# A change to a kernel

A Trainium2 kernel in raw Bass for eight cores. Each change is traced through the code before it is run; then its result is given, and at the end why.

## The inputs

From the reference program:

~~~python
D_MODEL = 1024
BATCH = 8
SEQ = 2048
DEPTH = 4
DEC_BATCH = 128
DEC_SEQ = 8
PAST_LEN = 16384
PAGE_SIZE = 128
E_MIX = 2 * D_MODEL
HEAD_DIM = 128
W_A = 6 * HEAD_DIM
W_B = 4 * HEAD_DIM
W_C = E_MIX - W_A - W_B
N_HEADS_A = W_A // HEAD_DIM
CHUNK = 128
POOL_WINDOWS = (2, 4, 8, 16)
N_POOL_GROUPS = len(POOL_WINDOWS)
POOL_GW = W_B // N_POOL_GROUPS
POOL_BUF = max(POOL_WINDOWS) - 1
CONV_W = 3
CONV_BUF = CONV_W - 1
EPS = 1e-6
IN_WIDTHS = (W_A, W_A, W_A, W_B, W_B, W_C, W_C, W_C, W_C)
IN_TOTAL = sum(IN_WIDTHS)
IN_SPLITS = tuple(int(s) for s in np.cumsum(IN_WIDTHS)[:-1])
kernel_name = "hymba_style_gmlp_pool_shortconv_decode_step"
def setup_inputs(seed: int = 0) -> dict:
    key = jax.random.key(seed)
    ks = jax.random.split(key, 16)
    f = jnp.float32
    nrm = lambda k, s: jax.random.normal(k, s, dtype=f)
    return {
        "x_prompt": nrm(ks[0], (BATCH, SEQ, D_MODEL)),
        "x_sample": nrm(ks[1], (DEC_BATCH, DEC_SEQ, D_MODEL)),
        "state_pool": nrm(ks[2], (DEPTH, DEC_BATCH, POOL_BUF, W_B)),
        "state_conv": nrm(ks[3], (DEPTH, DEC_BATCH, CONV_BUF, W_C)) * 0.5,
        "pre_norm_g": 1.0 + 0.05 * nrm(ks[4], (DEPTH, D_MODEL)),
        "w_in": nrm(ks[5], (DEPTH, D_MODEL, IN_TOTAL)) * D_MODEL ** -0.5,
        "v_norm_g": 1.0 + 0.05 * nrm(ks[6], (DEPTH, W_A)),
        "w_spatial": nrm(ks[7], (DEPTH, N_HEADS_A, CHUNK, CHUNK)) * CHUNK ** -0.5,
        "b_spatial": 1.0 + 0.1 * nrm(ks[8], (DEPTH, N_HEADS_A, CHUNK)),
        "w_pool_group": nrm(ks[9], (DEPTH, N_POOL_GROUPS, POOL_GW, POOL_GW)) * POOL_GW ** -0.5,
        "pool_scale": 1.0 + 0.1 * nrm(ks[10], (DEPTH, W_B)),
        "conv_w": nrm(ks[11], (DEPTH, CONV_W, W_C)) * CONV_W ** -0.5,
        "w_out": nrm(ks[12], (DEPTH, E_MIX, D_MODEL)) * E_MIX ** -0.5,
        "post_norm_g": 1.0 + 0.05 * nrm(ks[13], (DEPTH, D_MODEL)),
    }
~~~

## The kernel

This version passes the check below. Parts that the changes do not touch are left out, as marked.

~~~python
import numpy as np
from contextlib import ExitStack
import concourse.bass as bass
import concourse.mybir as mybir
from concourse.bass_utils import run_bass_kernel_spmd
F32 = mybir.dt.float32
BF16 = mybir.dt.bfloat16
AF = mybir.ActivationFunctionType
ALU = mybir.AluOpType
DEPTH = 4
D = 1024
SEQ = 2048
NCORE = 8
SB = 16
ST = 8
WA, WB, WC = 768, 512, 768
EIN = 6400
EPS = 1e-6
OFF_U, OFF_V, OFF_ZA, OFF_P, OFF_ZB, OFF_XC, OFF_BG, OFF_CG, OFF_ZC = (
    0, 768, 1536, 2304, 2816, 3328, 4096, 4864, 5632)
POOL_W = (2, 4, 8, 16)
GROUPS = [
# ... lines 23 to 26 left out
GT = 6
GTOK = GT * 128
NSLOT = 17
NSCR = 10
NX = 4
NHI = 3
NHO = 2
NT = 17
# ... lines 35 to 37 left out
PH = 16
# ... lines 39 to 46 left out
    icnt = np.zeros((128, 4, PH), np.float32)
# ... lines 48 to 51 left out
def _w_order():
    out = [(("p", gi), OFF_P + gi * 128, 128) for gi in range(4)]
    out += [("v0", OFF_V, 512), ("v1", OFF_V + 512, 256)]
    for h in range(6):
        out += [(("za", h), OFF_ZA + h * 128, 128), (("u", h), OFF_U + h * 128, 128)]
        if h < 4:
            out.append((("zb", h), OFF_ZB + h * 128, 128))
    for c in range(6):
        for n, o in (("zc", OFF_ZC), ("cg", OFF_CG), ("xc", OFF_XC), ("bg", OFF_BG)):
            out.append(((n, c), o + c * 128, 128))
    return out
W_ORDER = _w_order()
W_READ = []
# ... lines 65 to 70 left out
    def __init__(self):
        self.w = None
        self.r = {}
class Q:
    def __init__(self, h, sem, is_pe=False):
        self.h = h
        self.sem = sem
        self.count = 0
        self.waited = {}
        self.is_pe = is_pe
class DSem:
    def __init__(self, sem, shared=False):
        self.sem = sem
        self.count = 0
        if shared:
            SHARED[id(sem)] = self
SHARED = {}
def toks_of(rs):
    out = []
    for r in rs:
        if r.w is not None:
            out.append(r.w)
        out.extend(r.r.values())
    return out
def emit(q, fn, reads=(), writes=(), dsem=None, extra=()):
    deps = {}
    def add(tok):
        if tok is None:
            return
        s, v = tok
        k = id(s)
        if k in SHARED:
            v = SHARED[k].count
        if k not in deps or deps[k][1] < v:
            deps[k] = (s, v)
    for r in reads:
        add(r.w)
    for w in writes:
        add(w.w)
        for tok in w.r.values():
            add(tok)
    for tok in extra:
        add(tok)
    for k, (s, v) in deps.items():
        if q.is_pe and s is q.sem:
            continue
        if q.waited.get(k, 0) >= v:
            continue
        q.h.wait_ge(s, v)
        q.waited[k] = v
    ins = fn(q.h)
    if dsem is not None:
        dsem.count += 16
        ins.then_inc(dsem.sem, 16)
        tok = (dsem.sem, dsem.count)
    else:
        q.count += 1
        ins.then_inc(q.sem, 1)
        tok = (q.sem, q.count)
    for w in writes:
        w.w = tok
        w.r = {}
    for r in reads:
        k = id(tok[0])
        if k not in r.r or r.r[k][1] < tok[1]:
            r.r[k] = tok
    return tok
def build_nc():
    nc = bass.Bass("TRN2", target_bir_lowering=False)
    def din(name, shape):
        return nc.dram_tensor(name, list(shape), F32, kind="ExternalInput").ap()
    def dout(name, shape):
        return nc.dram_tensor(name, list(shape), F32, kind="ExternalOutput").ap()
# ... lines 144 to 160 left out
    icnt_d = din("icnt", [128, 4 * PH])
# ... lines 162 to 166 left out
    nsc_s = dout("nsc_s", [DEPTH, 128, 6 * 32])
    vs_o = dout("vs_o", [DEPTH, 128, WA])
    xd = nc.dram_tensor("xd", [NT, 128, D], F32).ap()
    hd = nc.dram_tensor("hd", [NT, 128, D], BF16).ap()
    with ExitStack() as es:
        E = es.enter_context
        def sb(name, shape, dt):
            return E(nc.sbuf_tensor("sb_" + name, list(shape), dt))
        PE = Q(nc.tensor, E(nc.semaphore("s_pe")), is_pe=True)
        ACT = Q(nc.scalar, E(nc.semaphore("s_act")))
        DVE = Q(nc.vector, E(nc.semaphore("s_dve")))
        POOL = Q(nc.gpsimd, E(nc.semaphore("s_pool")))
        SP = Q(nc.sync, E(nc.semaphore("s_sp")))
        all_dsems = []
        def mk_dsem(name, shared=False):
            d = DSem(E(nc.semaphore(name)), shared)
            all_dsems.append(d)
            return d
        ps = E(nc.psum_tensor("ps", [128, 4096], F32))
        bank_res = [Res() for _ in range(8)]
        cstb = sb("cstb", [128, 128], BF16)
        c32 = sb("c32", [128, C32_N, 128], F32)
        neghalf = sb("neghalf", [128, 1], F32)
        czero = sb("czero", [128, 2], F32)
        wmt = sb("wmt", [128, 6, 128], BF16)
        bdt = sb("bdt", [128, 6, 128], BF16)
        wpg = sb("wpg", [128, DEPTH * 4, 128], BF16)
        pscale = sb("pscale", [128, DEPTH * 4], F32)
        convw = sb("convw", [128, DEPTH * 6 * 3], F32)
        histc = sb("histc", [128, 6, 32], F32)
        scarry = sb("scarry", [128, 6, 32], F32)
        ccarry = sb("ccarry", [128, 6, 2], F32)
        pbs = sb("pbs", [128, 4, 23 * SB], F32)
        pbuf = sb("pbuf", [128, 4, PH + GTOK], F32)
        pw = sb("pw", [128, 2, PH + GTOK], F32)
        icnt = sb("icnt", [128, 4, PH], F32)
        stats = sb("stats", [128, 8], F32)
        pre_bc = sb("pre_bc", [128, D], F32)
        post_bc = sb("post_bc", [128, D], F32)
        vg_bc = sb("vg_bc", [128, WA], F32)
        b_bc = sb("b_bc", [128, 2, 768], F32)
        xs = sb("xs", [128, NX, D], F32)
        hout = sb("hout", [128, NHO, D], BF16)
        hT = sb("hT", [128, 8, GTOK], BF16)
        mix = sb("mix", [128, 16, GTOK], BF16)
        hin = mix[:, 12:16, :].rearrange("p k t -> p (k t)").rearrange("p (s d) -> p s d", s=NHI)
        vn = sb("vn", [128, GT, WA], BF16)
        wout = sb("wout", [128, 16, D], BF16)
        ring = sb("ring", [128, NSLOT * 1024], BF16)
        scr = sb("scr", [128, NSCR, 512], F32)
        R = {n: Res() for n in (
            "c32", "neghalf", "czero", "wmt", "bdt", "wpg", "pscale", "convw", "histc",
            "scarry", "ccarry", "icnt", "pre_bc", "post_bc", "vg_bc", "b_bc", "cid")}
        R_pbs = [Res() for _ in range(4)]
        R_pbuf = [Res() for _ in range(4)]
        R_pw = [Res(), Res()]
        R_xs = [Res() for _ in range(NX)]
        R_hin = [Res() for _ in range(NHI)]
        R_hout = [Res() for _ in range(NHO)]
        R_xd = [Res() for _ in range(NT)]
        R_hd = [Res() for _ in range(NT)]
        R_hT = [Res() for _ in range(GT)]
        R_mix = [[Res() for _ in range(2)] for _ in range(16)]
        R_vn = [Res() for _ in range(GT)]
        R_scr = [Res() for _ in range(NSCR)]
        R_stat = [Res() for _ in range(8)]
        R_wout = [Res() for _ in range(4)]
        d_setup = mk_dsem("d_setup", True)
        d_setup_sw = mk_dsem("d_setup_sw", True)
        d_cid = mk_dsem("d_cid")
        d_xs = [mk_dsem(f"d_xs{j}") for j in range(NX)]
        d_hT = [mk_dsem(f"d_hT{j}") for j in range(GT)]
        d_hout = [mk_dsem(f"d_hout{j}") for j in range(NHO)]
        d_par = {n: mk_dsem("d_" + n) for n in ("pre", "post", "vg", "b", "pbs", "histc")}
        d_pw = [mk_dsem(f"d_pw{j}") for j in range(2)]
        d_vs = mk_dsem("d_vs")
        d_nsp = mk_dsem("d_nsp", True)
        d_nsc = mk_dsem("d_nsc", True)
        d_wout = [mk_dsem(f"d_wout{i}") for i in range(4)]
        d_ring = [mk_dsem(f"d_r{i}") for i in range(16)]
        st_bank = [0]
        def alloc_banks(n=1):
            p = st_bank[0]
            if n == 2 and p % 2 == 1:
                p += 1
            if p + n > 8:
                p = 0
            st_bank[0] = p + n
            return p
        st_scr = [0]
        def alloc_scr(n=1):
            p = st_scr[0]
            if p + n > NSCR:
                p = 0
            st_scr[0] = p + n
            return p
        st_stat = [0]
        def alloc_stat():
            p = st_stat[0]
            st_stat[0] = (p + 1) % 8
            return p
        def bank(b, n=512):
            return ps[:, 512 * b:512 * b + n]
# ... lines 270 to 273 left out
        class WAlloc:
            pass
        def ring_try_alloc():
            if not pending:
                return False
            item = pending[0]
            n = item["slots"]
            pos = ring_state["pos"]
            if pos + n > NSLOT:
                if any(slot_owner[s] is not None for s in range(pos, NSLOT)):
                    return False
                pos = 0
            if any(slot_owner[s] is not None for s in range(pos, pos + n)):
                return False
            pending.pop(0)
            a = item["alloc"]
            a.slots = list(range(pos, pos + n))
            a.res = [slot_res[s] for s in a.slots]
            for s in a.slots:
                slot_owner[s] = a
            ring_state["pos"] = pos + n
            idx = ring_state["n"]
            ring_state["n"] += 1
            ds = d_ring[idx % 16]
            prev_tok = (ds.sem, ds.count) if ds.count > 0 else None
            ncols = item["ncols"]
            view = ring[:, pos * 1024:pos * 1024 + 8 * ncols].rearrange("p (k e) -> p k e", k=8)
            a.ap = view
            src = w_in[item["l"]][:, 8 * item["r0"]:8 * (item["r0"] + ncols)]
            flat = ring[:, pos * 1024:pos * 1024 + 8 * ncols]
            emit(POOL, lambda g: g.dma_start(out=flat, in_=src), writes=a.res, dsem=ds,
                 extra=[prev_tok] if prev_tok else [])
            return True
        def pump():
            while ring_try_alloc():
                pass
        def release(a):
            for s in a.slots:
                slot_owner[s] = None
            pump()
        def need(a):
            guard = 0
            while not hasattr(a, "slots"):
                assert ring_try_alloc(), "weight ring deadlock (increase NSLOT)"
                guard += 1
                assert guard < 100
            return a
        pass_list = [(g, l) for l in range(DEPTH) for g in range(len(GROUPS))]
        wsched = {}
        for (g, l) in pass_list:
            d = {}
            for name, r0, ncols in W_READ:
                a = WAlloc()
                pending.append({"alloc": a, "l": l, "r0": r0, "ncols": ncols, "slots": ncols // 128})
                d[name] = a
            wsched[(g, l)] = d
        def act(out, in_, func, reads, writes, scale=1.0, accum=None):
            kw = {}
            if accum is not None:
                kw["accum_out"] = accum
            return emit(ACT, lambda a: a.activation(out=out, in_=in_, func=func, scale=scale, **kw),
                        reads=reads, writes=writes)
        def dve_tt(out, in0, in1, op, reads, writes):
            return emit(DVE, lambda v: v.tensor_tensor(out=out, in0=in0, in1=in1, op=op),
                        reads=reads, writes=writes)
        def dve_stt(out, in0, scalar, in1, op0, op1, reads, writes):
            return emit(DVE, lambda v: v.scalar_tensor_tensor(out=out, in0=in0, scalar=scalar, in1=in1,
                                                              op0=op0, op1=op1),
                        reads=reads, writes=writes)
        def dve_copy(out, in_, reads, writes):
            return emit(DVE, lambda v: v.tensor_copy(out, in_), reads=reads, writes=writes)
        def rstd_from(si):
            col = stats[:, si:si + 1]
            emit(POOL, lambda g: g.tensor_scalar(out=col, in0=col, scalar1=EPS, scalar2=None, op0=ALU.add),
                 reads=[R_stat[si]], writes=[R_stat[si]])
            emit(POOL, lambda g: g.tensor_tensor(out=col, in0=col, in1=neghalf[:], op=ALU.pow),
                 reads=[R_stat[si], R["neghalf"]], writes=[R_stat[si]])
            return col
        st_rot = {"xs": 0, "hin": 0, "hout": 0}
        def rot(name, n):
            p = st_rot[name]
            st_rot[name] = (p + 1) % n
            return p
        def setup_loads():
            emit(SP, lambda s_: s_.dma_start(out=c32[:].rearrange("p a b -> p (a b)"), in_=cst32_d),
                 writes=[R["c32"]], dsem=d_setup)
            emit(SP, lambda s_: s_.dma_start(out=pscale[:], in_=pscale_d), writes=[R["pscale"]], dsem=d_setup)
            emit(SP, lambda s_: s_.dma_start(out=convw[:], in_=convw_d), writes=[R["convw"]], dsem=d_setup)
            emit(SP, lambda s_: s_.dma_start(out=icnt[:].rearrange("p a b -> p (a b)"), in_=icnt_d),
                 writes=[R["icnt"]], dsem=d_setup)
        def setup_pool():
            emit(POOL, lambda g_: g_.dma_start(out=cstb[:], in_=cstb_d), writes=[R["cid"]], dsem=d_cid)
            emit(POOL, lambda g_: g_.memset(neghalf[:], -0.5), writes=[R["neghalf"]])
            emit(POOL, lambda g_: g_.memset(czero[:], 0.0), writes=[R["czero"]])
            for gi in range(4):
                emit(DVE, lambda v_, gi=gi: v_.memset(pbuf[:, gi, 0:PH], 0.0), writes=[R_pbuf[gi]])
        def warm_up():
            act(stats[:, 0:1], czero[:, 0:1], AF.Square, reads=[R["czero"]], writes=[R_stat[0]])
            emit(DVE, lambda v_: v_.memset(mix[:, 0, 0:512], 0.0), writes=R_mix[0])
            fill_pe(24)
        def fill_pe(k):
            def fill(pe):
                for _ in range(k):
                    ins = pe.matmul(bank(7), lhsT=mix[:, 0, 0:128], rhs=mix[:, 0, 0:512], start=True, stop=True)
                return ins
            emit(PE, fill, reads=R_mix[0], writes=[bank_res[7]])
        def setup_wpg():
            emit(POOL, lambda g_: g_.dma_start(out=wpg[:], in_=w_pg.rearrange("l g d e -> d (l g) e")),
                 writes=[R["wpg"]], dsem=d_setup_sw)
        def stage_spatial(src, i):
            emit(SP, lambda q: q.dma_start(out=pw[:, i, 0:768], in_=src), writes=[R_pw[i]], dsem=d_pw[i])
        def mask_spatial(dst, dname, i, mask):
            dve_tt(dst[:], pw[:, i, 0:768].rearrange("p (a b) -> p a b", a=6),
                   c32[:, mask, :].unsqueeze(1).to_broadcast([128, 6, 128]), ALU.mult,
                   reads=[R_pw[i], R["c32"]], writes=[R[dname]])
        def load_sample_layer(l):
            emit(SP, lambda q: q.dma_start(out=pbs[:, :, 0:15 * SB],
                                           in_=sp_in[l].rearrange("p (g t) -> p g t", g=4)),
                 writes=R_pbs, dsem=d_par["pbs"])
            emit(SP, lambda q: q.dma_start(out=histc[:].rearrange("p c k -> p (c k)"), in_=sc_in[l]),
                 writes=[R["histc"]], dsem=d_par["histc"])
        def load_pre(l, q=SP):
            emit(q, lambda q: q.dma_start(out=pre_bc[:], in_=pre_g[l]), writes=[R["pre_bc"]], dsem=d_par["pre"])
        def load_post(l):
            emit(SP, lambda q: q.dma_start(out=post_bc[:], in_=post_g[l]), writes=[R["post_bc"]], dsem=d_par["post"])
        def load_vg(l):
            emit(SP, lambda q: q.dma_start(out=vg_bc[:], in_=v_g[l]), writes=[R["vg_bc"]], dsem=d_par["vg"])
        def load_b(l):
            emit(SP, lambda q: q.dma_start(out=b_bc[:].rearrange("p a b -> p (a b)"), in_=b_sp[l]),
                 writes=[R["b_bc"]], dsem=d_par["b"])
        def wout_piece(l, k):
            src = w_out[l].rearrange("p (k d) -> p k d", k=16)
            q4 = k // 4
            ex = toks_of([R_wout[q4]]) if k % 4 == 0 else []
            emit(POOL, lambda q: q.dma_start(out=wout[:, k, :], in_=src[:, k, :]), dsem=d_wout[q4], extra=ex)
            if k % 4 == 3:
                R_wout[q4].w = (d_wout[q4].sem, d_wout[q4].count)
                R_wout[q4].r = {}
        def load_x(l, t, q=SP):
            s = rot("xs", NX)
            if l == 0:
                src = x_s if t == 16 else x_p[t * 128:(t + 1) * 128, :]
                rd = []
            else:
                src = xd[t]
                rd = [R_xd[t]]
            emit(q, lambda q_: q_.dma_start(out=xs[:, s, :], in_=src), reads=rd, writes=[R_xs[s]], dsem=d_xs[s])
            return s
        def load_hT(j, t):
            emit(SP, lambda q: q.dma_start_transpose(out=hT[:, :, j * 128:(j + 1) * 128], in_=hd[t]),
                 reads=[R_hd[t]], writes=[R_hT[j]], dsem=d_hT[j])
        def norm_rows(s, dst, R_dst):
            si = alloc_stat()
            ju = alloc_scr()
            act(scr[:, ju, :].bitcast(BF16), xs[:, s, :], AF.Square, reads=[R_xs[s]],
                writes=[R_scr[ju], R_stat[si]], scale=float(D) ** -0.5, accum=stats[:, si:si + 1])
            rs = rstd_from(si)
            dve_stt(dst, xs[:, s, :], rs, pre_bc[:], ALU.mult, ALU.mult,
                    reads=[R_xs[s], R_stat[si], R["pre_bc"]], writes=[R_dst])
        def norm_to_hd(s, t):
            o = rot("hout", NHO)
            norm_rows(s, hout[:, o, :], R_hout[o])
            emit(SP, lambda q: q.dma_start(out=hd[t], in_=hout[:, o, :]), reads=[R_hout[o]], writes=[R_hd[t]],
                 dsem=d_hout[o])
        def t_job(j, s):
            b = alloc_banks()
            pb = bank(b).bitcast(BF16)
            def tr(pe):
                for k in range(8):
                    ins = pe.transpose(out=pb[:, k * 128:(k + 1) * 128], in_=hin[:, s, k * 128:(k + 1) * 128],
                                       identity=cstb[:])
                return ins
            emit(PE, tr, reads=[R_hin[s], R["cid"]], writes=[bank_res[b]])
            act(hT[:, :, j * 128:(j + 1) * 128], pb.rearrange("p (k t) -> p k t", k=8), AF.Copy,
                reads=[bank_res[b]], writes=[R_hT[j]])
        def v_job(g, l, j):
            tiles, sts = GROUPS[g]
            nt = len(tiles)
            t = tiles[j]
            W = wsched[(g, l)]
            is_s = (t == 16)
            b = alloc_banks(2)
            def vjob(pe):
                for (c0, n, bo) in ((0, 512, 0), (512, 256, 1)):
                    for k in range(8):
                        ins = pe.matmul(ps[:, 512 * (b + bo):512 * (b + bo) + n],
                                        lhsT=hT[:, k, j * 128:(j + 1) * 128],
                                        rhs=W[f"v{bo}"].ap[:, k, 0:n], start=(k == 0), stop=(k == 7))
                return ins
            emit(PE, vjob, reads=[R_hT[j]] + W["v0"].res + W["v1"].res, writes=[bank_res[b], bank_res[b + 1]])
            vps = ps[:, 512 * b:512 * b + WA]
            si = alloc_stat()
            ju = alloc_scr()
            act(scr[:, ju, :].bitcast(BF16)[:, 0:WA], vps, AF.Square, reads=[bank_res[b], bank_res[b + 1]],
                writes=[R_scr[ju], R_stat[si]], scale=float(WA) ** -0.5, accum=stats[:, si:si + 1])
            rs = rstd_from(si)
            if is_s:
                sv = alloc_scr(2)
                R_sv = [R_scr[sv], R_scr[sv + 1]]
                stg = scr[:, sv:sv + 2, :].rearrange("p a b -> p (a b)")[:, 0:WA]
            dve_stt(vn[:, j, :], vps, rs, vg_bc[:], ALU.mult, ALU.mult,
                    reads=[bank_res[b], bank_res[b + 1], R_stat[si], R["vg_bc"]], writes=[R_vn[j]])
            if is_s:
                dve_stt(stg, vps, rs, vg_bc[:], ALU.mult, ALU.mult,
                        reads=[bank_res[b], bank_res[b + 1], R_stat[si], R["vg_bc"]], writes=R_sv)
                emit(SP, lambda q: q.dma_start(out=vs_o[l], in_=stg), reads=R_sv, dsem=d_vs)
        def in_job(b, wa, sts_i):
            j0, n, _ = sts_i
            N = n * 128
            def f(pe):
                for k in range(8):
                    ins = pe.matmul(bank(b, N), lhsT=wa.ap[:, k, :], rhs=hT[:, k, j0 * 128:j0 * 128 + N],
                                    start=(k == 0), stop=(k == 7))
                return ins
            emit(PE, f, reads=[R_hT[j0 + jj] for jj in range(n)] + wa.res, writes=[bank_res[b]])
        def np_of(sts_i):
            j0, n, is_s = sts_i
            return (n - 1 if is_s else n) * 128
        def p_job(g, l, gi, si_):
            sti = GROUPS[g][1][si_]
            j0, n, is_s = sti
            b = alloc_banks()
            in_job(b, need(wsched[(g, l)][("p", gi)]), sti)
            Np = np_of(sti)
            act(pbuf[:, gi, PH + j0 * 128:PH + j0 * 128 + Np], bank(b, Np), AF.Copy,
                reads=[bank_res[b]], writes=[R_pbuf[gi]])
            if is_s:
                act(pbs[:, gi, 15 * SB:23 * SB], ps[:, 512 * b + Np:512 * b + Np + 128], AF.Copy,
                    reads=[bank_res[b]], writes=[R_pbs[gi]])
        later = []
        def later_pop(n):
            for _ in range(min(n, len(later))):
                later.pop(0)()
        def window_ops(src, n0, n, step, w, R_src):
            cur, R_cur, off, k = src, R_src, 0, 1
            buf = 0
            while k < w:
                ext = (w - 2 * k) * step
                a = n0 - ext
                ln = n + ext
                o, i0, i1 = (pw[:, buf, 0:ln], cur[:, a - off:a - off + ln],
                             cur[:, a - off - k * step:a - off - k * step + ln])
                later.append(lambda o=o, i0=i0, i1=i1, r_=R_cur, w_=R_pw[buf]:
                             dve_tt(o, i0, i1, ALU.add, reads=[r_], writes=[w_]))
                cur, R_cur, off = pw[:, buf, :], R_pw[buf], a
                buf ^= 1
                k *= 2
            return cur[:, n0 - off:n0 - off + n], R_cur
        def pool_vec(g, l, gi):
            tiles, sts = GROUPS[g]
            w = POOL_W[gi]
            Np = sum(np_of(x) for x in sts)
            dv = mix[:, 6 + gi, :]
            R_d = R_mix[6 + gi]
            src = pbuf[:, gi, :]
            sv, R_s = window_ops(src, PH, Np, 1, w, R_pbuf[gi])
            def tail():
                dve_stt(dv[:, 0:Np], sv, 1.0 / w, src[:, PH:PH + Np], ALU.mult, ALU.subtract,
                        reads=[R_s, R_pbuf[gi]], writes=R_d)
                if tiles[0] == 0:
                    dve_tt(sv[:, 0:PH], sv[:, 0:PH], icnt[:, gi, :], ALU.mult, reads=[R_s, R["icnt"]], writes=[R_s])
                    dve_tt(dv[:, 0:PH], sv[:, 0:PH], src[:, PH:2 * PH], ALU.subtract,
                           reads=[R_s, R_pbuf[gi]], writes=R_d)
                if g < len(GROUPS) - 1:
                    dve_copy(src[:, 0:PH], src[:, Np:Np + PH], reads=[R_pbuf[gi]], writes=[R_pbuf[gi]])
                else:
                    emit(DVE, lambda v_: v_.memset(src[:, 0:PH], 0.0), writes=[R_pbuf[gi]])
            later.append(tail)
            if sts[-1][2]:
                srs = pbs[:, gi, :]
                sv2, R_s2 = window_ops(srs, 15 * SB, 128, SB, w, R_pbs[gi])
                later.append(lambda: dve_stt(dv[:, Np:Np + 128], sv2, 1.0 / w, srs[:, 15 * SB:23 * SB],
                                             ALU.mult, ALU.subtract, reads=[R_s2, R_pbs[gi]], writes=R_d))
        def zb_job(g, l, gi, si_):
            sti = GROUPS[g][1][si_]
            N = sti[1] * 128
            b = alloc_banks()
            in_job(b, need(wsched[(g, l)][("zb", gi)]), sti)
            gz = alloc_scr()
            act(scr[:, gz, 0:N], bank(b, N), AF.Silu, reads=[bank_res[b]], writes=[R_scr[gz]])
            return gz
        def wpg_job(g, l, gi, si_, gz):
            j0, n, _ = GROUPS[g][1][si_]
            N = n * 128
            b = alloc_banks()
            dv = mix[:, 6 + gi, j0 * 128:j0 * 128 + N]
            emit(PE, lambda pe: pe.matmul(bank(b, N), lhsT=wpg[:, l * 4 + gi, :], rhs=dv, start=True, stop=True),
                 reads=[R_mix[6 + gi][si_], R["wpg"]], writes=[bank_res[b]])
            dve_stt(dv, bank(b, N), pscale[:, l * 4 + gi:l * 4 + gi + 1], scr[:, gz, 0:N], ALU.mult, ALU.mult,
                    reads=[bank_res[b], R_scr[gz], R["pscale"]], writes=[R_mix[6 + gi][si_]])
        def pool_state_out(l):
            emit(SP, lambda q: q.dma_start(
                out=nsp_p[l].rearrange("p (a b) -> p a b", a=4), in_=pbuf[:, :, 512:512 + PH]),
                 reads=R_pbuf, dsem=d_nsp)
            emit(SP, lambda q: q.dma_start(out=nsp_s[l].rearrange("p (g t) -> p g t", g=4),
                                           in_=pbs[:, :, 8 * SB:23 * SB]),
                 reads=R_pbs, dsem=d_nsp)
# ... lines 571 to 575 left out
            def ojob(pe):
                for half in range(2):
                    for k in range(16):
                        ins = pe.matmul(bank(b + half), lhsT=mix[:, k, j * 128:(j + 1) * 128],
                                        rhs=wout[:, k, half * 512:(half + 1) * 512],
                                        start=(k == 0), stop=(k == 15))
                return ins
# ... lines 583 to 605 left out
        def conv_state_out(l):
            emit(SP, lambda q: q.dma_start(out=nsc_p[l], in_=ccarry[:].rearrange("p a b -> p (a b)")),
                 reads=[R["ccarry"]], dsem=d_nsc)
            emit(SP, lambda q: q.dma_start(out=nsc_s[l], in_=scarry[:].rearrange("p a b -> p (a b)")),
                 reads=[R["scarry"]], dsem=d_nsc)
        def pool_phase(g, l, order, hook):
            nst = len(GROUPS[g][1])
            done = [0] * 4
            for i, (gi, si_) in enumerate(order):
                p_job(g, l, gi, si_)
                done[gi] += 1
                if done[gi] == nst:
                    release(wsched[(g, l)][("p", gi)])
                    pool_vec(g, l, gi)
                hook(i)
        def v_phase(g, l, hook):
            W = wsched[(g, l)]
            need(W["v0"])
            need(W["v1"])
            for j in range(len(GROUPS[g][0])):
                v_job(g, l, j)
                hook(j)
            release(W["v0"])
            release(W["v1"])
        def a_phase(g, l, hook):
            W = wsched[(g, l)]
            sts = GROUPS[g][1]
            for h in range(6):
                wza = need(W[("za", h)])
                wu = need(W[("u", h)])
                t1s = []
                for si_, sti in enumerate(sts):
                    j0, n, is_s = sti
                    N = n * 128
                    b = alloc_banks()
                    in_job(b, wza, sti)
                    ga = alloc_scr()
                    act(scr[:, ga, 0:N], bank(b, N), AF.Silu, reads=[bank_res[b]], writes=[R_scr[ga]])
                    b = alloc_banks()
                    in_job(b, wu, sti)
                    t1 = alloc_scr()
                    t1s.append(t1)
                    dve_tt(scr[:, t1, 0:N], bank(b, N), scr[:, ga, 0:N], ALU.mult,
                           reads=[bank_res[b], R_scr[ga]], writes=[R_scr[t1]])
                release(wza)
                release(wu)
                for si_, (j0, n, is_s) in enumerate(sts):
                    N = n * 128
                    npr = n - 1 if is_s else n
                    b = alloc_banks()
                    def sjob(pe, b=b, j0=j0, n=n, npr=npr):
                        for jj in range(n):
                            o = ps[:, 512 * b + jj * 128:512 * b + (jj + 1) * 128]
                            rhs = wmt[:, h, :] if jj < npr else bdt[:, h, :]
                            ins = pe.matmul(o, lhsT=vn[:, j0 + jj, h * 128:(h + 1) * 128], rhs=rhs,
                                            start=True, stop=True)
                        return ins
                    emit(PE, sjob, reads=[R_vn[j0 + jj] for jj in range(n)] + [R["wmt"], R["bdt"]],
                         writes=[bank_res[b]])
                    t1 = t1s[si_]
                    sm = alloc_scr()
                    for (c0, m, k) in ((0, npr, 0), (npr, n - npr, 1)):
                        if m == 0:
                            continue
                        bv = b_bc[:, k, h * 128:(h + 1) * 128]
                        o_ = scr[:, sm, c0 * 128:(c0 + m) * 128]
                        i_ = ps[:, 512 * b + c0 * 128:512 * b + (c0 + m) * 128]
                        if m > 1:
                            bv = bv.unsqueeze(1).to_broadcast([128, m, 128])
                            o_ = o_.rearrange("p (n t) -> p n t", n=m)
                            i_ = i_.rearrange("p (n t) -> p n t", n=m)
                        dve_tt(o_, i_, bv, ALU.add, reads=[bank_res[b], R["b_bc"]], writes=[R_scr[sm]])
                    dve_tt(mix[:, h, j0 * 128:j0 * 128 + N], scr[:, sm, 0:N], scr[:, t1, 0:N], ALU.mult,
                           reads=[R_scr[sm], R_scr[t1]], writes=[R_mix[h][si_]])
                later_pop(4 if g == 2 else 2)
                if h < 4:
                    if h == 3:
                        later_pop(len(later))
                    gzs = [zb_job(g, l, h, si_) for si_ in range(len(sts))]
                    release(W[("zb", h)])
                    for si_ in range(len(sts)):
                        wpg_job(g, l, h, si_, gzs[si_])
                hook(h)
        def c_phase(g, l, hook):
            W = wsched[(g, l)]
            sts = GROUPS[g][1]
            for c in range(6):
                wzc = need(W[("zc", c)])
                wcg = need(W[("cg", c)])
                wxc = need(W[("xc", c)])
# ... lines 696 to 698 left out
                for si_, sti in enumerate(sts):
                    j0, n, is_s = sti
                    N = n * 128
                    b = alloc_banks()
                    in_job(b, wzc, sti)
                    gc = alloc_scr()
                    act(scr[:, gc, 0:N], bank(b, N), AF.Silu, reads=[bank_res[b]], writes=[R_scr[gc]])
                    b = alloc_banks()
                    in_job(b, wcg, sti)
                    cgs = alloc_scr()
                    act(scr[:, cgs, 0:N], bank(b, N), AF.Copy, reads=[bank_res[b]], writes=[R_scr[cgs]])
                    b = alloc_banks()
                    in_job(b, wxc, sti)
                    cb_ = si_ % 2
                    cxb = pw[:, cb_, :]
                    R_cx = R_pw[cb_]
                    npr = n - 1 if is_s else n
                    Np = npr * 128
                    y = alloc_scr()
                    segs = []
                    late_c = []
                    if npr > 0:
                        first = g == 0 and si_ == 0
                        act(cxb[:, 0:2], czero[:] if first else ccarry[:, c, :], AF.Copy,
                            reads=[R["czero"] if first else R["ccarry"]], writes=[R_cx])
                        dve_tt(cxb[:, 2:2 + Np], bank(b, Np), scr[:, cgs, 0:Np], ALU.mult,
                               reads=[bank_res[b], R_scr[cgs]], writes=[R_cx])
                        late_c.append(lambda: act(ccarry[:, c, :], cxb[:, Np:Np + 2], AF.Copy,
                                                  reads=[R_cx], writes=[R["ccarry"]]))
                        segs.append(([cxb[:, 0:Np], cxb[:, 1:1 + Np], cxb[:, 2:2 + Np]],
                                     scr[:, y, 0:Np]))
                    if is_s:
                        o_s = (2 + Np) if npr > 0 else 0
                        cx = cxb[:, o_s:o_s + 10 * SB]
                        act(cx[:, 0:2 * SB], histc[:, c, :], AF.Copy, reads=[R["histc"]], writes=[R_cx])
                        dve_tt(cx[:, 2 * SB:10 * SB], ps[:, 512 * b + Np:512 * b + Np + 128],
                               scr[:, cgs, Np:Np + 128], ALU.mult,
                               reads=[bank_res[b], R_scr[cgs]], writes=[R_cx])
                        late_c.append(lambda: act(scarry[:, c, :], cx[:, 8 * SB:10 * SB], AF.Copy,
                                                  reads=[R_cx], writes=[R["scarry"]]))
                        segs.append(([cx[:, 0:8 * SB], cx[:, SB:9 * SB], cx[:, 2 * SB:10 * SB]],
                                     scr[:, y, Np:Np + 128]))
                    for (taps, yv) in segs:
                        emit(ACT, lambda a_, yv=yv, taps=taps: a_.activation(out=yv, in_=taps[0], func=AF.Copy, scale=cw[:, 0:1]),
                             reads=[R_cx, R["convw"]], writes=[R_scr[y]])
                        dve_stt(yv, taps[1], cw[:, 1:2], yv, ALU.mult, ALU.add,
                                reads=[R_cx, R["convw"], R_scr[y]], writes=[R_scr[y]])
                        dve_stt(yv, taps[2], cw[:, 2:3], yv, ALU.mult, ALU.add,
                                reads=[R_cx, R["convw"], R_scr[y]], writes=[R_scr[y]])
                    for f_ in late_c:
                        f_()
                    b = alloc_banks()
                    in_job(b, wbg, sti)
                    dve_tt(scr[:, gc, 0:N], bank(b, N), scr[:, gc, 0:N], ALU.mult,
                           reads=[bank_res[b], R_scr[gc]], writes=[R_scr[gc]])
                    dve_tt(mix[:, 10 + c, j0 * 128:j0 * 128 + N], scr[:, y, 0:N], scr[:, gc, 0:N], ALU.mult,
                           reads=[R_scr[y], R_scr[gc]], writes=[R_mix[10 + c][si_]])
                release(wcg)
                release(wxc)
                release(wzc)
                release(wbg)
                hook(c)
        def run_pass(pi):
            g, l = pass_list[pi]
            tiles, sts = GROUPS[g]
            nt = len(tiles)
            last = pi == len(pass_list) - 1
            nxt = None if last else pass_list[pi + 1]
            ntiles = [] if last else GROUPS[nxt[0]][0]
            gmaj = [(gi, si_) for gi in range(4) for si_ in range(2)]
            xq = []
            if pi == 0:
                sl = [load_x(0, 0)]
                load_pre(0)
                sl += [load_x(0, 1), load_x(0, 2), load_x(0, 3)]
                def after_x(k):
                    n = 16 * (1 + k // NX)
                    POOL.h.wait_ge(d_xs[k % NX].sem, n)
                    POOL.waited[id(d_xs[k % NX].sem)] = n
                def nr(k):
                    norm_rows(sl[k], hin[:, k % NHI, :], R_hin[k % NHI])
                def tj(k, n):
                    t_job(k, k % NHI)
                    if n:
                        fill_pe(n)
                def pj(gi, si_):
                    p_job(g, l, gi, si_)
                warm_up()
                nr(0)
                nr(1)
                sl.append(load_x(0, 4))
                tj(0, 8)
                after_x(2)
                ring_try_alloc()
                nr(2)
                sl.append(load_x(0, 5))
                tj(1, 5)
                after_x(3)
                ring_try_alloc()
                nr(3)
                tj(2, 4)
                setup_loads()
                load_vg(0)
                pj(0, 0)
                after_x(4)
                ring_try_alloc()
                ring_try_alloc()
                nr(4)
                pj(1, 0)
                tj(3, 0)
                pump()
                nr(5)
                pj(2, 0)
                tj(4, 0)
                pj(3, 0)
                tj(5, 0)
                for gi in range(4):
                    pj(gi, 1)
                    release(wsched[(g, l)][("p", gi)])
                    pool_vec(g, l, gi)
                    later_pop(2 if gi else 0)
                setup_wpg()
                w32 = mix[:, 10:12, :].rearrange("p k t -> p (k t)").bitcast(F32)
                R_w32 = R_mix[10] + R_mix[11]
                emit(SP, lambda q: q.dma_start(out=w32, in_=w_sp[0]), writes=R_w32, dsem=d_pw[1])
                load_b(0)
            else:
                def hook(i):
                    if i == 2:
                        while carry_over:
                            carry_over.pop(0)()
                    elif i > 2:
                        later_pop(2 if g == 2 else 1)
                pool_phase(g, l, gmaj, hook)
            wo = list(range(16)) if g == 0 else []
            init_t = list(GROUPS[pi + 1][0]) if pi < 2 else []
            init_s = []
            def init_load():
                if init_t:
                    t = init_t.pop(0)
                    init_s.append((load_x(0, t), t))
            if pi == 1:
                load_pre(0)
            def hook(j):
                if wo and pi > 0:
                    wout_piece(l, wo.pop(0))
                if j >= 3 or nt - j <= 3:
                    init_load()
                later_pop(2 if g == 2 else 1)
                if pi == 0 and j == 4:
                    dve_tt(wmt[:], w32.rearrange("p (a b) -> p a b", a=6),
                           c32[:, C32_MASKP, :].unsqueeze(1).to_broadcast([128, 6, 128]), ALU.mult,
                           reads=R_w32 + [R["c32"]], writes=[R["wmt"]])
            v_phase(g, l, hook)
            if g == 0:
                load_post(l)
            def hook(h):
                if g == 2 and h == 3:
                    pool_state_out(l)
                if wo and (pi > 0 or h >= 2):
                    wout_piece(l, wo.pop(0))
                if init_s:
                    norm_to_hd(*init_s.pop(0))
                    init_load()
            a_phase(g, l, hook)
            def hook(c):
                for _ in range(3 if pi == 0 else 1):
                    if wo:
                        wout_piece(l, wo.pop(0))
                if c == 1 and (g == 0 or pi == 1) and l + 1 < DEPTH:
                    load_pre(l + 1)
                if c == 0 and g == 2 and l + 1 < DEPTH:
                    load_vg(l + 1)
                    load_b(l + 1)
                if c == 0 and g == 1:
                    load_sample_layer(l)
                if c == 4:
                    for k in range(3):
                        xq.append(load_x(l, tiles[k]))
            c_phase(g, l, hook)
            if g == 2:
                conv_state_out(l)
            stage = None
            if g == 1:
                stage_spatial(w_sm[l], 0)
                stage = lambda: mask_spatial(bdt, "bdt", 0, C32_MASKS)
            elif g == 2 and l + 1 < DEPTH:
                stage_spatial(w_sp[l + 1], 1)
                stage = lambda: mask_spatial(wmt, "wmt", 1, C32_MASKP)
# ... lines 888 to 891 left out
            for j in range(nt):
                post = out_job(g, l, j, xq[j])
                while pend_norm:
                    pend_norm.pop(0)()
                post()
                if norm_l:
                    pend_norm.append(lambda s=xq[j], t=tiles[j]: norm_to_hd(s, t))
                if j + 3 < nt:
                    xq.append(load_x(l, tiles[j + 3]))
                if j == 2 and stage is not None:
                    stage()
            carry_over.extend(pend_norm)
        carry_over = []
        setup_pool()
        for pi in range(len(pass_list)):
            run_pass(pi)
        for dsm in all_dsems:
            if dsm.count:
                nc.sync.wait_ge(dsm.sem, dsm.count)
    return nc
_CACHE = {}
# ... lines 913 to 921 left out
    cstb, cst32, icnt = _host_consts()
# ... lines 923 to 954 left out
    res = run_bass_kernel_spmd(nc, in_maps, core_ids=list(range(NCORE)))
    rs = res.results
# ... lines 957 to 973 left out
~~~

## The check

Each version is built for the chip and then run in the instruction-level simulator with its race detector on. The run must end, and the outputs must be finite and agree with the reference within bounds. A version can fail by a data race, a semaphore race, a deadlock, NaN or inf, wrong values, a read of memory that it has not written, or a refusal by the build. The simulator fills memory that was never written with NaN and refuses most reads of bytes that still belong to an earlier tile.

## Change 1, to the kernel above

~~~diff
--- before.py
+++ after.py
@@ -233,6 +233,7 @@
         R_wout = [Res() for _ in range(4)]
         d_setup = mk_dsem("d_setup", True)
         d_setup_sw = mk_dsem("d_setup_sw", True)
+        d_icnt = mk_dsem("d_icnt")
         d_cid = mk_dsem("d_cid")
         d_xs = [mk_dsem(f"d_xs{j}") for j in range(NX)]
         d_hT = [mk_dsem(f"d_hT{j}") for j in range(GT)]
@@ -359,8 +360,6 @@
                  writes=[R["c32"]], dsem=d_setup)
             emit(SP, lambda s_: s_.dma_start(out=pscale[:], in_=pscale_d), writes=[R["pscale"]], dsem=d_setup)
             emit(SP, lambda s_: s_.dma_start(out=convw[:], in_=convw_d), writes=[R["convw"]], dsem=d_setup)
-            emit(SP, lambda s_: s_.dma_start(out=icnt[:].rearrange("p a b -> p (a b)"), in_=icnt_d),
-                 writes=[R["icnt"]], dsem=d_setup)
         def setup_pool():
             emit(POOL, lambda g_: g_.dma_start(out=cstb[:], in_=cstb_d), writes=[R["cid"]], dsem=d_cid)
             emit(POOL, lambda g_: g_.memset(neghalf[:], -0.5), writes=[R["neghalf"]])
@@ -474,8 +473,10 @@
             dve_stt(vn[:, j, :], vps, rs, vg_bc[:], ALU.mult, ALU.mult,
                     reads=[bank_res[b], bank_res[b + 1], R_stat[si], R["vg_bc"]], writes=[R_vn[j]])
             if is_s:
-                dve_stt(stg, vps, rs, vg_bc[:], ALU.mult, ALU.mult,
-                        reads=[bank_res[b], bank_res[b + 1], R_stat[si], R["vg_bc"]], writes=R_sv)
+                emit(ACT, lambda a: a.activation(out=stg, in_=vps, func=AF.Copy, scale=rs),
+                     reads=[bank_res[b], bank_res[b + 1], R_stat[si]], writes=R_sv)
+                emit(POOL, lambda q: q.tensor_tensor(out=stg, in0=stg, in1=vg_bc[:], op=ALU.mult),
+                     reads=R_sv + [R["vg_bc"]], writes=R_sv)
                 emit(SP, lambda q: q.dma_start(out=vs_o[l], in_=stg), reads=R_sv, dsem=d_vs)
         def in_job(b, wa, sts_i):
             j0, n, _ = sts_i
@@ -677,7 +678,7 @@
                         dve_tt(o_, i_, bv, ALU.add, reads=[bank_res[b], R["b_bc"]], writes=[R_scr[sm]])
                     dve_tt(mix[:, h, j0 * 128:j0 * 128 + N], scr[:, sm, 0:N], scr[:, t1, 0:N], ALU.mult,
                            reads=[R_scr[sm], R_scr[t1]], writes=[R_mix[h][si_]])
-                later_pop(4 if g == 2 else 2)
+                later_pop(2 if h == 0 else 3)
                 if h < 4:
                     if h == 3:
                         later_pop(len(later))
@@ -768,6 +769,9 @@
             gmaj = [(gi, si_) for gi in range(4) for si_ in range(2)]
             xq = []
             if pi == 0:
+                W0 = wsched[(g, l)]
+                emit(SP, lambda s_: s_.dma_start(out=icnt[:].rearrange("p a b -> p (a b)"), in_=icnt_d),
+                     writes=[R["icnt"]], dsem=d_icnt)
                 sl = [load_x(0, 0)]
                 load_pre(0)
                 sl += [load_x(0, 1), load_x(0, 2), load_x(0, 3)]
@@ -783,30 +787,25 @@
                         fill_pe(n)
                 def pj(gi, si_):
                     p_job(g, l, gi, si_)
+                for _ in range(4):
+                    ring_try_alloc()
                 warm_up()
                 nr(0)
                 nr(1)
                 sl.append(load_x(0, 4))
                 tj(0, 8)
-                after_x(2)
-                ring_try_alloc()
                 nr(2)
                 sl.append(load_x(0, 5))
                 tj(1, 5)
-                after_x(3)
-                ring_try_alloc()
                 nr(3)
                 tj(2, 4)
-                setup_loads()
                 load_vg(0)
                 pj(0, 0)
+                nr(4)
                 after_x(4)
-                ring_try_alloc()
-                ring_try_alloc()
-                nr(4)
+                pump()
                 pj(1, 0)
                 tj(3, 0)
-                pump()
                 nr(5)
                 pj(2, 0)
                 tj(4, 0)
@@ -817,7 +816,11 @@
                     release(wsched[(g, l)][("p", gi)])
                     pool_vec(g, l, gi)
                     later_pop(2 if gi else 0)
+                v1 = W0["v1"].res[0].w
+                SP.h.wait_ge(*v1)
+                SP.waited[id(v1[0])] = v1[1]
                 setup_wpg()
+                setup_loads()
                 w32 = mix[:, 10:12, :].rearrange("p k t -> p (k t)").bitcast(F32)
                 R_w32 = R_mix[10] + R_mix[11]
                 emit(SP, lambda q: q.dma_start(out=w32, in_=w_sp[0]), writes=R_w32, dsem=d_pw[1])
@@ -840,7 +843,7 @@
             if pi == 1:
                 load_pre(0)
             def hook(j):
-                if wo and pi > 0:
+                if wo and (pi > 0 or j >= 2):
                     wout_piece(l, wo.pop(0))
                 if j >= 3 or nt - j <= 3:
                     init_load()
@@ -855,14 +858,14 @@
             def hook(h):
                 if g == 2 and h == 3:
                     pool_state_out(l)
-                if wo and (pi > 0 or h >= 2):
+                if wo:
                     wout_piece(l, wo.pop(0))
                 if init_s:
                     norm_to_hd(*init_s.pop(0))
                     init_load()
             a_phase(g, l, hook)
             def hook(c):
-                for _ in range(3 if pi == 0 else 1):
+                for _ in range(2 if pi == 0 else 1):
                     if wo:
                         wout_piece(l, wo.pop(0))
                 if c == 1 and (g == 0 or pi == 1) and l + 1 < DEPTH:
~~~

### Trace

1. The hunks in order.
- H1: new semaphore `d_icnt`, not shared.
- H2: the `icnt` load leaves `setup_loads`; `d_setup` now ends at 48 instead of 64.
- H3: the sample tile's `stg` is made by an ACT copy of `vps` (banks b, b+1) with `scale=rs`, then a POOL multiply by `vg_bc`.
- H4: `later_pop` count in `a_phase` becomes 2 for h=0, else 3.
- H5: `W0` is named; `icnt` is loaded first on SP with `d_icnt`.
- H6: four `ring_try_alloc()` before `warm_up`; `after_x(2)`, `after_x(3)` removed; `pump()` moved; `setup_loads()` removed here.
- H7: SP waits on the token of `v1`; `setup_loads()` follows `setup_wpg()`.
- H8, H9, H10: conditions and counts for `wout_piece`.

2. `icnt`. The reader `tail` names `R["icnt"]`, so DVE waits `d_icnt` >= 16. One DMA owns that semaphore, so 16 means all landed.

3. Late `setup_loads`. Does any reader of `c32`, `pscale`, `convw` come before it? `c32` is read at v hook j=4, `pscale` in `wpg_job`, `convw` in `c_phase`: all emitted after H7. `d_setup` is shared, so each waits for the full count 48. Before H7 only `icnt` was read from this group, and it has moved out.

4. Ring in pass 0. The four allocations give p0..p3 slots 0..3 on `d_r0..d_r3`. `pump()` after `after_x(4)` gives v0 slots 4..7, v1 slots 8..9, then seven single slots 10..16. So `W0["v1"].res` exists at H7, assuming `W_READ` (left out) follows `W_ORDER`. Its token is (`d_r5`, 16). After the four releases the allocation index reaches 16, which reuses `d_r0` behind `prev_tok`; `d_r5` is not reused before index 21. The removed `after_x` waits guarded only POOL's issue time: the ring DMAs read DRAM weights. `after_x(4)` waits `d_xs0` >= 32, the second load on slot 0, which depends on `nr(0)`, whose POOL ops precede the wait. No cycle forms.

5. `wout` pieces. Pass 0 has tiles 0..5 (`tj(0..5)`): v hooks j=2..5 issue 4, a hooks 6, c hooks 2 each for c=0..2, giving 6. The sum is 16, so `k % 4 == 3` sets all four `R_wout` tokens before `out_job`. For pi>0 the v and a conditions were already true and c stays at 1.

6. H3. ACT may read PSUM and take a [128,1] pointer scale. `R_stat[si]` makes it wait for POOL's pow. Can it read the banks together with the DVE `dve_stt` into `vn`? `emit` adds for reads only `add(r.w)`. Both ops list `bank_res[b]` under reads, so both wait for PE and for `rs`, and neither waits for the other. `R_sv` orders ACT only against earlier scratch users. The Trainium skill, "PSUM — Partial Sum Buffer", states that a ScalarE read with a VectorE read on one bank and quadrant raises a collision. Both start when the same POOL tick arrives. This is an unordered two-engine access of banks b, b+1, first met in pass 2 (g=2, l=0) at the last v_job. In the old code the Square precedes the DVE read through the `rs` chain. The POOL multiply touches SBUF only, and waits on ACT through `R_sv`.

7. H4: size of `later`. Windows 2, 4, 8, 16 give 1, 2, 3, 4 adds plus a tail: 2, 3, 4, 5 items, 14 in all, cumulative 2, 5, 9, 14. With the sample part (`sts[-1][2]`) each doubles: 4, 6, 8, 10, cumulative 4, 10, 18, 28. `wpg_job(h)` reads `mix[:, 6+h, :]`, so all items of group gi=h must be popped before it is emitted.

8. Groups 0 and 1, pi>0. `pool_vec` for gi is queued at i=1,3,5,7. Hooks i=3..7 pop 1 each: 5. `GROUPS` is left out; 17 tiles with GT=6 and `pbuf[:, :, 512:512+PH]` read after the carry copy fit 6, 6, 5 tiles. v hooks pop 6, total 11. h=0: 13 >= 2; h=1: 14 >= 5; h=2: 14 >= 9. Enough. Pass 0 pops 0+2+2+2 = 6, then 6, then 2: 14.

9. Group 2. Pool hooks pop 2 each: at i=3, 10 queued, popped 2; i=4, 4; i=5, 6; i=6, 8; i=7, 10. With 5 tiles (12..15 and 16) the v hooks pop 10, total 20. Check of the tile count: Np = 512 puts the last 16 prompt columns at PH+496..PH+512 = 512..528, matching `pbuf[:, :, 512:512 + PH]`, so g=2 has four prompt tiles plus the sample. This also corrects step 8's remark: the state is read from columns 512..528 directly, not from the carry. After v_phase 20 >= 18. New counts: h=0: 22 >= 4; h=1: 25 >= 10; h=2: 28 >= 18; h=3 drains the rest. The items are popped in list order, so the `pw` ping-pong keeps its order through `R_pw`. `pool_state_out` at h=3 follows the drain. H4 does no harm.

10. Scratch rotation. H3 leaves `alloc_scr` calls unchanged. `stg` is held by `R_sv`; the output DMA reads it after POOL's write, and later writers wait on `d_vs`. `load_vg(l+1)` writes `R["vg_bc"]` and now also waits for POOL's read, which is recorded.

11. Next writer of banks b, b+1. The ACT read is recorded in `bank_res[b].r` under the ACT semaphore at its highest tick, so a later matmul waits for both readers.

12. POOL ordering. The multiply waits on ACT's tick; ACT's copy waits on POOL's earlier pow. POOL's later ring DMAs wait on PE readers that do not depend on anything behind them on POOL; every wait points to an earlier emitted instruction, so no deadlock follows. H7's SP wait also points to an earlier DMA.

13. `w32` on `d_pw[1]`: unchanged, still after the `hin` overlap region is untouched (mix 10:12 against hin 12:16).

14. Weighing. Steps 2 to 5 and 7 to 13 close on printed waits and counts. One fault stays open: step 6, ACT `activation(out=stg, in_=vps ...)` and DVE `dve_stt(vn[:, j, :], vps ...)` reading the same two PSUM banks with no semaphore between them, both released by the same `R_stat[si]` tick. No line orders them on any schedule. No earlier fault was found. The forecast is a PSUM bank conflict at the sample tile's v_job of pass 2; the doubt is whether two reads get flagged, in which case the values would be right.

Verdict before the run: it fails with a data race (chance of passing: 40 in 100).

### Result

The version failed with a data race.

~~~text
PsumBankConflict: PSUM bank conflict (core 0): DVE READ(ps) and the earlier Activation READ(ps) both use PSUM bank 6, partitions 0-31, and nothing orders them: the earlier instruction is Activation instruction #254 and engine DVE is only synchronized with Activation instructions through #253.
Prior Instruction I-4998 : ACT Activation out=[dt.float32@sb_scr_set+2048:[[5120, 128], [1, 768]]] in=[dt.float32@ps_set+3072:[[4096, 128], [1, 768]], 0, dt.float32@sb_stats_set+1:[[8, 128], [1, 1]], 0] func=ActivationFunctionType.Copy  update:S[s_act]++1
Current Instruction I-4996 : DVE TensorScalarPtr out=[dt.bfloat16@sb_vn_set+3072:[[4608, 128], [1, 768]]] in=[dt.float32@ps_set+3072:[[4096, 128], [1, 768]], dt.float32@sb_stats_set+1:[[8, 128], [1, 1]], dt.float32@sb_vg_bc_set:[[768, 128], [1, 768]]] op0=AluOpType.mult reverse0=False op1=AluOpType.mult reverse1=False apply_transpose=False is_tensor_scalar_addr=False is_scalar_tensor_tensor=True is_tensor_tensor_scan=False negate_second_output=False  update:S[s_dve]++1
~~~

## Trying a fix

Step 6 found this fault. Bank 6 is offset 3072 / 512 in `ps`; Activation #254, I-4998, is the new copy into `stg`, and DVE's I-4996 is the `dve_stt` into `vn`. The copy needs a wait on that DVE token.

~~~diff
--- before.py
+++ after.py
@@ -471,9 +471,9 @@
                 R_sv = [R_scr[sv], R_scr[sv + 1]]
                 stg = scr[:, sv:sv + 2, :].rearrange("p a b -> p (a b)")[:, 0:WA]
-            dve_stt(vn[:, j, :], vps, rs, vg_bc[:], ALU.mult, ALU.mult,
+            vn_tok = dve_stt(vn[:, j, :], vps, rs, vg_bc[:], ALU.mult, ALU.mult,
                     reads=[bank_res[b], bank_res[b + 1], R_stat[si], R["vg_bc"]], writes=[R_vn[j]])
             if is_s:
                 emit(ACT, lambda a: a.activation(out=stg, in_=vps, func=AF.Copy, scale=rs),
-                     reads=[bank_res[b], bank_res[b + 1], R_stat[si]], writes=R_sv)
+                     reads=[bank_res[b], bank_res[b + 1], R_stat[si]], writes=R_sv, extra=[vn_tok])
                 emit(POOL, lambda q: q.tensor_tensor(out=stg, in0=stg, in1=vg_bc[:], op=ALU.mult),
                      reads=R_sv + [R["vg_bc"]], writes=R_sv)
~~~

`dve_stt` returns its token, and `extra` makes ACT wait for it before reading either bank. The DVE instruction depends only on work emitted before it, so the wait closes no cycle. Both bank reads stay recorded for the next PE writer. No buffer or semaphore is added, and the `stg` chain through POOL and SP is unchanged. The remaining risk is a second fault in the moved loads or `wout` pieces, though their printed counts hold. Chance of passing: 90 in 100.

The patched version passed the check.

The pass confirms that a wait on `vn_tok` orders the ScalarE copy behind the DVE read; the patched version was not run on a chip. This cures the fault, and the ScalarE copy, the POOL multiply and the other hunks stay. It gives up the overlap of the two reads, which the bank rule forbids. No other printed place lets two engines read one bank unordered; `out_job` is partly left out. No run tested the moved loads or the `wout` counts alone.

## Why change 1 failed

The deciding rule is in the Trainium skill, "PSUM — Partial Sum Buffer": two engines may not touch one bank and quadrant at once, even read against read. In the passing kernel both reads after the Square ran on DVE, and the `rs` chain ordered the Square ahead of them.

A chip would be harmed whenever the two reads overlap: that page reports a `PSUM_COLLISION` error and wrong data for colliding readers (not run here).

The trace in hindsight. Step 6 decided it: it quoted `add(r.w)`, found no wait between the two readers and applied the bank rule. The pop counts of steps 7 to 9 and the 16 `wout` pieces of step 5 recount correctly.

Step 8 is false in "read after the carry copy": for the last group `tail` takes the `memset` branch and no carry copy runs; step 9 corrected this. Step 1 numbers the hunks to H10, but the diff has nine: the last holds both the `if wo:` change and the `c_phase` hook count.

Step 4 rested on the left-out `W_READ`, steps 8 and 9 on the left-out `GROUPS`. The offset `sb_vn_set+3072` gives j = 3072/768 = 4 and fits the inferred five tiles. The result settles step 14's doubt: two reads are flagged. The trace named no second fault, and the patched version showed none.

To carry over. When a change moves a read of a PSUM tile to another engine, list every other engine's access to that bank and find the wait between them. A dependency helper that orders readers only behind the last writer leaves a ScalarE read and a VectorE read of one bank unordered, unless another dependency, such as the `rs` chain here, orders them.
